# A change to a kernel

A Trainium2 kernel in raw Bass. Each change is traced through the code before it is run; then its result is given, and at the end why.

## The inputs

From the reference program:

~~~python
D_MODEL = 1024
BATCH = 1
SEQ = 256
DEPTH = 2
CHUNK = 64
MEM_LEN = 256
Q_BLOCK = 128
N_MIXERS = 2
DA_HEADS = 6
DA_HEAD_DIM = 64
DA_WIDTH = DA_HEADS * 2 * DA_HEAD_DIM
HG_HEADS = 6
HG_KEY_DIM = 128
HG_VAL_DIM = 128
HG_KEY_WIDTH = HG_HEADS * HG_KEY_DIM
HG_VAL_WIDTH = HG_HEADS * HG_VAL_DIM
MEM_HEADS = 4
MEM_HEAD_DIM = 64
MEM_WIDTH = MEM_HEADS * MEM_HEAD_DIM
MIX_WIDTH = DA_WIDTH + MEM_WIDTH
D_FF_DENSE = 2816
N_EXPERTS = 8
TOP_K = 2
D_FF_EXPERT = 3584
EPS = 1e-6
MASK_VALUE = -1e30
N_A = (DEPTH + 1) // 2
N_B = DEPTH // 2
F32 = jnp.float32
DEPTH_2 = 1
D_MIX = D_MODEL
GLA_HEADS = 4
GLA_DV = (D_MIX // 2) // GLA_HEADS
GLA_DK = GLA_DV // 2
GLA_GATE_RANK = 16
GLA_TAU = 16.0
GLA_CHUNK = 64
MOBA_HEADS = 8
MOBA_HD = (D_MIX - GLA_HEADS * GLA_DV) // MOBA_HEADS
MOBA_BLOCK = 256
MOBA_TOPK = 3
MOBA_QCHUNK = 8
REL_BUCKETS = 32
REL_MAX_DIST = 128
D_FF = 4 * D_MODEL
N_ADA = 6
GLA_QK_W = GLA_HEADS * GLA_DK
GLA_V_W = GLA_HEADS * GLA_DV
D_IN = sum(IN_WIDTHS)
def setup_inputs(seed=0):
    out = dict(first_inputs(seed))
    for name, value in second_inputs(seed + 1).items():
        if name != "x":
            out[name + "_2"] = value
    return out
def setup_inputs(seed=0):
    import zlib
    import numpy as np
    out = dict(_drawn_inputs(seed))
    spreads = {}
    factors = {'a_lam_k1': 3.059,
     'a_lam_q2': 3.217,
     'a_subln': 6.119,
     'a_mem_norm': 8.0,
     'b_norm_mix': 4.196,
     'b_out_norm': 8.0,
     'b_mem_norm': 8.0,
     'dense_norm': 4.298,
     'b_gla_gate_2': 3.188,
     'g_gla_out_2': 3.45,
     'moe_norm': 8.0}
    for name, (base, spread) in spreads.items():
        noise = np.random.default_rng([zlib.crc32(name.encode()), seed]).standard_normal(out[name].shape)
        drawn = base * np.exp(spread * noise) if base else spread * noise
        out[name] = __import__('jax').numpy.asarray(drawn.astype(out[name].dtype))
    for name, factor in factors.items():
        out[name] = (out[name] * factor).astype(out[name].dtype)
    return out
~~~

## The kernel

This version passes the check below. Parts that the changes do not touch are left out, as marked.

~~~python
from contextlib import ExitStack
import numpy as np
import concourse.bass as bass
from concourse import mybir
F32 = mybir.dt.float32
F32R = mybir.dt.float32r
BF16 = mybir.dt.bfloat16
I32 = mybir.dt.int32
U32 = mybir.dt.uint32
ALU = mybir.AluOpType
ACT = mybir.ActivationFunctionType
AX = mybir.AxisListType
P = 128
SEQ = 256
TILES = SEQ // P
D = 1024
KC = D // P
# ... lines 18 to 27 left out
EXPERTS = 8
# ... lines 29 to 46 left out
UNIT = 2048
# ... lines 48 to 52 left out
EXPERT_STEPS = FF_EXPERT // EHID
# ... lines 54 to 56 left out
C_IDENT, C_LATER, C_IOTA, C_TREE = 0, P, 2 * P, 3 * P
# ... lines 58 to 60 left out
C_ALL = C_BEFORE + EXPERTS * EXPERTS
# ... lines 62 to 78 left out
        at = (TILES - 1 - tile) * SEQ
# ... lines 80 to 109 left out
def program(nc, A, consts, buckets, out, semaphores, numbers, known, stages, capacity):
    ctx = ExitStack()
    def sb(name, shape, dt=F32, stack=ctx):
        return stack.enter_context(nc.sbuf_tensor(name, shape, dt))
    def semaphore(name):
# ... lines 115 to 117 left out
    def at(*label):
        if known is None:
            return semaphore("prep_dry"), 1
        name, n = known[label]
        return semaphore(name), n
    with ctx:
# ... lines 124 to 128 left out
        over = ExitStack()
        plain = sb("plain", [P, 2, KC * SEQ], F32, over)
# ... lines 131 to 133 left out
        con = sb("con", [P, C_ALL])
        mix = sb("mix", [P, TILES, D])
# ... lines 136 to 146 left out
        headsq = sb("headsq", [P, TILES * HG_HEADS])
        neg_lam = sb("neg_lam", [P, 4])
# ... lines 149 to 155 stand in the diff
        even2 = sb("even2", [P, 8])
        even = sb("even", [P, 32])
        ident = con[:, C_IDENT:C_IDENT + P]
        over = ExitStack()
# ... lines 160 to 169 left out
        slot_hi = sb("slot_hi", [P, 2, KC, P], F32R, over)
# ... lines 171 to 173 left out
        e_gated = sb("e_gated", [P, EHID], F32, over)
        slot_lo = sb("slot_lo", [P, 2, KC, P], F32R, over)
# ... lines 176 to 182 stand in the diff
        pairs_eq = sb("pairs_eq", [P, TILES, 64], F32, over)
        rank = sb("rank", [P, TILES, EXPERTS], F32, over)
# ... lines 185 to 189 left out
        token_row = sb("token_row", [P, EXPERTS], U32, over)
# ... lines 191 to 205 left out
        bank = [ctx.enter_context(nc.psum_tensor(f"bank{i}", [P, 512], F32)) for i in range(8)]
# ... lines 207 to 210 left out
        G = {}
# ... lines 212 to 231 left out
        ring = Ring("")
        more_ring = Ring("more_", G["experts"], RING)
        block_out = semaphore("block_out")
        dense_half = semaphore("dense_half")
        gain_in = [semaphore("gain_in0"), semaphore("gain_in1")]
        loaded = {n: semaphore(f"in_{n}") for n in
# ... lines 238 to 241 left out
        y_cleared = semaphore("y_cleared")
# ... lines 243 to 251 left out
        def scale_col(name, t):
# ... lines 253 to 258 stand in the diff
        block = ctx.enter_context(nc.Block())
        def wide(ap):
            return ap.rearrange("l (k p) n -> p (l k) n", p=P)
        W = {"kv_a": wide(A["a_w_mem_kv"]), "kv_b": wide(A["b_w_mem_kv"]), "a_in": wide(A["a_w_in"]),
# ... lines 263 to 280 left out
        def rel_places():
            return work[0:BUCKETS + 1, 0:8], work[0:BUCKETS + 1, 8:520], work[0:8, 520:1032]
# ... lines 283 to 423 left out
        pick = taken_a
        h_again = rows[:, :, :]
        def y_place(e, again):
            return y_dram.rearrange("(e two p) d -> p e two d", two=2, p=P)[:, bass.ds(e, 1), again, :].rearrange("p e d -> p (e d)")
# ... lines 428 to 436 left out
        class ExpertLoop(Loop):
            def __init__(self, name):
# ... lines 439 to 441 left out
                self.listed = semaphore(f"{name}_tokens_listed")
                self.rows_in = [semaphore(f"{name}_rows_in{i}") for i in range(2)]
                self.rows_turned = semaphore(f"{name}_rows_turned")
                self.slots_hi = semaphore(f"{name}_slots_hi")
                self.slots_lo = semaphore(f"{name}_slots_lo")
# ... lines 447 to 506 left out
        def _(sp):
            def load(R, g, rounds, src, split):
# ... lines 509 to 513 left out
                for n in range(2):
# ... lines 515 to 519 left out
                    sp.dma_start(d, c).then_inc(R.landed[g % RING], 16)
            def half(n):
# ... lines 522 to 529 left out
                return u.rearrange("p (k n) -> p k n", k=2)
            sp.dma_start(mix[:, :, :], A["mem"][0].rearrange("(t p) d -> p t d", p=P)).then_inc(loaded["mem"], 16)
# ... lines 532 to 540 stand in the diff
                        load_block(name, j)
            if have("dense"):
# ... lines 543 to 555 left out
            if have("experts"):
                def experts(R):
# ... lines 558 to 601 left out
        def _(pool):
# ... lines 603 to 626 left out
            relx, onehot, relout = rel_places()
            pool.memset(relx, 1.0).then_inc(S("relx"), 1)
            pool.wait_ge(*S.last())
            pool.dma_start(relx[0:BUCKETS, :], A["rel_bias_2"]).then_inc(loaded["rel"], 16)
            pool.dma_start(onehot, buckets).then_inc(loaded["rel"], 16)
            lam4 = lam_place()
            for n, name in enumerate(("a_lam_q1", "a_lam_q2", "a_lam_k1", "a_lam_k2")):
                pool.dma_start(lam4[:, n, :], A[name][0].partition_broadcast(P)).then_inc(loaded["lam"], 16)
            pool.dma_start(lb[:, 0, :], A["b_lb_logits"].rearrange("l (h p) -> p (l h)", p=P),
                           allow_slow_non_contiguous=True).then_inc(loaded["lb"], 16)
            pool.dma_start(b_gate[:, :], A["b_gla_gate_2"].rearrange("l (g p) -> p (l g)", p=P),
# ... lines 638 to 643 stand in the diff
            if have("diff"):
                load_gain()
            if have("experts"):
                pool.memset(y_zero[:, :], 0.0).then_inc(S("y zero"), 1)
# ... lines 648 to 655 stand in the diff
                load_gain()
# ... lines 657 to 664 stand in the diff
                load_gain()
                load_gain()
# ... lines 667 to 673 stand in the diff
                                            bass.IndirectOffsetOnAxis(ap=token_row[:, e:e + 1], axis=0))\
                        .then_inc(L.rows_in[e % 2], 16)
                def store(e):
                    pool.wait_ge(L.y_out, e + 2)
                    pool.dma_start(y_place(e, 0), y_rows[:, e % 2, :]).then_inc(L.y_stored, 16)
                    pool.wait_ge(L.y_stored, 16 * (e + 1))
                    pool.sem_inc(L.y_free, 1)
# ... lines 681 to 687 stand in the diff
                    if e + 3 < EXPERTS:
                        gather(e + 3)
                    store(e)
                pool.wait_ge(*at("route", "y_row"))
                pool.wait_ge(*at("experts run"))
# ... lines 693 to 697 left out
            if have("ada"):
                pool.wait_ge(*at("experts done"))
                for n in range(1, N_ADA // 2):
                    load_ada(pool, ada[:, 2 * n - 2:2 * n, :], n)
                pool.dma_start(w_gate[:, :], A["w_gla_gate_2"][0]).then_inc(loaded["wgate"], 16)
# ... lines 703 to 726 left out
        def flat(ap):
            return ap.rearrange("p a b -> p (a b)")
        NORM_BLOCKS = [(kc, t) for kc in range(KC) for t in range(TILES)]
        @block.scalar
        def _(act):
            S = Signals("scalar", semaphore, numbers)
            S.stage("prep")
            def split_hi(R, g, rounds, n=UNIT):
                u = g - R.first
                act.wait_ge(R.landed[g % RING], 32 * (u // RING + 1) + 32 * rounds)
                before = u - SPLIT + 1 + R.credit
                if before > 0:
                    act.wait_ge(R.hi_used, before + RING * rounds)
                    act.wait_ge(R.lo, before + RING * rounds)
                act.activation(w_hi[:, g % SPLIT, 0:n], raw[:, g % RING, 0:n], ACT.Copy).then_inc(R.hi, 1)
# ... lines 742 to 747 left out
            def squares(name, src, junk, ready):
                act.wait_ge(*ready)
                n = NORMS.index(name)
                act.activation(junk, src[:, 0, :], ACT.Square, accum_out=squares_of[:, n, 0:1]).then_inc(S(name, "squares"), 1)
# ... lines 752 to 781 left out
            def leave(name, j, dst, normed=None):
# ... lines 783 to 786 left out
                for t in range(TILES):
                    out_ = act.activation(dst[:, t, c:c + n], bank[2 * ((B[name] + j) % 3) + t][:, 0:n], ACT.Copy,
                                          scale=1.0 if normed is None else scale_col(normed, t))
                out_.then_inc(block_out, 1)
            def product(name, dst, meanwhile=None, behind=None, normed=None):
                for j, (c, n) in enumerate(COLS[name]):
                    for h in range(2 if j else 0):
                        split_hi(ring, G[name] + 2 * j + h, 0, 4 * n)
                    if j > 0 and dst is not None:
                        leave(name, j - 1, dst, normed)
                        if behind is not None:
                            behind(j - 1)
                if meanwhile is not None:
                    meanwhile()
                if dst is not None:
                    leave(name, len(COLS[name]) - 1, dst, normed)
# ... lines 803 to 866 left out
            def decayed_out(d):
# ... lines 868 to 875 left out
                for n, (t, h0, m) in enumerate(out_pieces(d)):
                    c = act.activation(mix[:, t, h0 * P:(h0 + m) * P], bank[n][:, 0:m * P], ACT.Copy)
# ... lines 878 to 883 stand in the diff
                           .then_inc(L.gated, 1)
# ... lines 885 to 904 left out
            def prepare():
                act.wait_ge(*at("lam sums"))
# ... lines 907 to 914 stand in the diff
                S.stage("memory")
                load_sqrt()
                act.wait_ge(loaded["first column"], 16)
# ... lines 918 to 924 left out
                act.wait_ge(loaded["columns"], 16 * (len(GAIN_COLS) - 1))
# ... lines 926 to 934 left out
                split_hi(ring, G["kv_b"] + 1, 0)
                squares("x", x, proj[:, 0, D:2 * D], (loaded["x"], 16))
                deviation("x")
# ... lines 938 to 943 stand in the diff
                split_hi(ring, G["a_in"] + 1, 0)
# ... lines 945 to 966 left out
            if have("dense"):
# ... lines 968 to 970 left out
                split_hi(ring, G["dense"], 0)
                load_sqrt()
                split_hi(ring, G["dense"] + 1, 0)
                squares("dense", x, mix[:, 0, :], at("a_out", "added", 1))
# ... lines 975 to 981 stand in the diff
            if have("b_in"):
# ... lines 983 to 991 left out
                def leave_b(j):
                    c, n = COLS["b_in"][j]
                    act.wait_ge(ring.used, G["b_in"] + 2 * j + 2)
                    if j == 0:
                        act.wait_ge(*at("b", "scale"))
# ... lines 997 to 1033 left out
            if have("b_out"):
                S.stage("b_out")
                turn_split("mix_b", G["b_out"])
                product("b_out", None)
# ... lines 1038 to 1049 stand in the diff
                act.activation(ratio[:, 1, :], ratio[:, 0, :], ACT.Exp).then_inc(S("route", "exp"), 1)
            if have("experts"):
                S.stage("experts")
                def experts(R, L, again):
# ... lines 1054 to 1059 left out
                    def hidden_hi(p, n):
                        act.wait_ge(L.turned, n)
                        act.activation(flat(e_hid_hi[:, :, :]), bank[2 * p][:, :], ACT.Copy).then_inc(L.hid_hi, 1)
                    def slots(buffer, n):
                        act.wait_ge(L.rows_turned, n)
                        for k in range(2):
                            c = act.activation(flat(slot_hi[:, buffer, 4 * k:4 * k + 4, :]), bank[6 + k][:, :], ACT.Copy)
                        c.then_inc(L.slots_hi, 1)
                    def y_leaves(buffer, g, rounds, e):
# ... lines 1069 to 1073 left out
                        if again:
                            act.wait_ge(L.y_out, e + 2)
                            act.dma_start(y_place(e, 1), y_rows[:, buffer, :]).then_inc(L.y_stored, 16)
                            act.wait_ge(L.y_stored, 16 * e + 16)
                            act.sem_inc(L.y_free, 1)
                    def first():
                        g = G["experts"]
# ... lines 1081 to 1089 stand in the diff
                        split_hi(R, FIRST_STEP, 0)
                        split_hi(R, FIRST_STEP + 1, 0)
                    def pair(d, last):
                        r = PAIR_STEPS * d
                        for j in range(PAIR_STEPS):
                            g, n = FIRST_STEP + RING * j, PAIR_STEPS * d + j + 1
                            p, half, step = j % 2, j // EXPERT_STEPS, j % EXPERT_STEPS
# ... lines 1097 to 1196 left out
        def _(dve):
            S = Signals("vector", semaphore, numbers)
            S.stage("prep")
            def f32(ap):
                return ap.bitcast(F32)
            def split_lo(R, g, rounds, n=UNIT):
                u = g - R.first
                dve.wait_ge(R.hi, u + 1 + R.credit + RING * rounds)
                before = u - SPLIT + 1 + R.credit
                if before > 0:
                    dve.wait_ge(R.used, before + RING * rounds)
                dve.tensor_tensor(w_lo[:, g % SPLIT, 0:n], raw[:, g % RING, 0:n], f32(w_hi[:, g % SPLIT, 0:n]),
                                  ALU.subtract).then_inc(R.lo, 1)
# ... lines 1210 to 1242 left out
            def squares(name, src, junk, ready):
                n = NORMS.index(name)
                dve.wait_ge(*ready)
                dve.tensor_tensor_reduce(junk, src[:, 1, :], src[:, 1, :], 1.0, 0.0, ALU.mult, ALU.add, squares_of[:, n, 1:2])\
                   .then_inc(S(name, "squares, second tile"), 1)
# ... lines 1248 to 1253 left out
            def inverse(name):
                n = NORMS.index(name)
                dve.wait_ge(*at(name, "deviation"))
                dve.reciprocal(scale_of[:, n, :], scale_of[:, n, :]).then_inc(S(name, "scale"), 1)
# ... lines 1258 to 1269 left out
            def biases(heads):
                for i in heads:
                    slope = 2.0 ** (-8.0 * (i + 1) / DA_HEADS)
                    o = dve.scalar_tensor_tensor(out=diff_bias(i), in0=con[:, C_DIST:C_DIST + SEEN], scalar=-slope,
                                                 in1=con[:, C_MASK:C_MASK + SEEN], op0=ALU.mult, op1=ALU.add)
                o.then_inc(S("diff biases", heads[-1]), 1)
# ... lines 1276 to 1323 left out
            def product(name, added, gate=None, behind=None, ahead=0):
                def add(j):
                    c, n = COLS[name][j]
                    dve.wait_ge(ring.used, G[name] + 2 * j + 2)
                    for t in range(TILES):
                        y = bank[2 * ((B[name] + j) % 3) + t][:, 0:n]
                        if gate is not None:
                            dve.tensor_tensor(mix[:, t, c:c + n], y, gate[:, c:c + n], ALU.mult).then_inc(S(), 1)
                            dve.wait_ge(*S.last())
                            y = mix[:, t, c:c + n]
                        o = dve.tensor_tensor(x[:, t, c:c + n], x[:, t, c:c + n], y, ALU.add)
                    o.then_inc(block_out, 1)
                    numbers[(name, "added", j)] = ("block_out", B[name] + j + 1)
                for j, (c, n) in enumerate(COLS[name]):
                    for h in range(0 if j >= ahead else 2, 2):
                        split_lo(ring, G[name] + 2 * j + h, 0, 4 * n)
                        if added and j > 0 and h == 0:
                            add(j - 1)
                    if behind is not None:
                        behind(j)
                if added:
                    add(len(COLS[name]) - 1)
# ... lines 1346 to 1450 left out
            def keep(d, level):
# ... lines 1452 to 1460 left out
                else:
                    half, n = P // 2, 1 << (level - 1)
# ... lines 1463 to 1478 left out
            def decays(d, level):
                n = 1 << (level - 1)
                before, after = (z.rearrange("p g (b two n) -> p (g b) two n", two=2, n=n) for z in (d.before, d.after))
# ... lines 1482 to 1497 left out
            def ada_sum(count):
                for n in range(ada_done[0], min(ada_done[0] + count, ADA_ROWS if have("ada") else 0)):
                    a, k = n // KC, n % KC
                    acc, c = work[:, a * D:(a + 1) * D], c_col[:, k:k + 1]
                    if n == 0:
                        dve.wait_ge(*at("ada", "c"))
                    dve.wait_ge(ada_in[n % ADA_BUFFERS], 16 * (n // ADA_BUFFERS + 1))
                    if k == 0:
                        dve.tensor_scalar(acc, ada_row(n), c, None, ALU.mult).then_inc(ada_ready, 1)
                    else:
                        dve.wait_ge(ada_ready, n)
                        dve.scalar_tensor_tensor(out=acc, in0=ada_row(n), scalar=c, in1=acc, op0=ALU.mult, op1=ALU.add)\
                           .then_inc(ada_ready, 1)
                    ada_done[0] = n + 1
            def mlp_round(R, L, g, rounds, step, nt, n):
# ... lines 1513 to 1515 left out
                        dve.scalar_tensor_tensor(out=hid[:, p, t, :], in0=bank[2 * p + t][:, HID:2 * HID], scalar=scale_col("dense", t),
                                                 in1=gated[:, p, t, :], op0=ALU.mult, op1=ALU.mult).then_inc(L.hidden, 1)
                def hidden_lo(p):
                    for t in range(nt):
                        dve.wait_ge(L.hid_hi, nt * (step + p) + t + 1)
                        dve.tensor_tensor(hid_lo[:, p, :, t * P:(t + 1) * P],
                                          bank[2 * p + t][:, 0:HID].rearrange("p (k s) -> p k s", k=2),
                                          f32(hid_hi[:, p, :, t * P:(t + 1) * P]), ALU.subtract).then_inc(L.hid_lo, 1)
                if n == 2:
                    split_lo(R, g, rounds)
# ... lines 1526 to 1532 stand in the diff
                    split_lo(R, g + 3, rounds)
                hidden_lo(0)
                if n == 2:
                    ada_sum(2)
                    split_lo(R, g + 4, rounds)
                    hidden(1)
                    split_lo(R, g + 5, rounds)
                    hidden_lo(1)
                    ada_sum(3)
# ... lines 1542 to 1581 left out
            if have("a_in"):
# ... lines 1583 to 1588 left out
                dve.wait_ge(loaded["lb"], 16)
                dve.tensor_tensor(lb[:, 1, :], lb[:, 0, :], lb[:, 0, :], ALU.subtract).then_inc(S("lb shifted"), 1)
                dve.wait_ge(*at("lam exp"))
                dve.tensor_tensor(neg_lam[:, 2:3], neg_lam[:, 1:2], neg_lam[:, 0:1], ALU.subtract).then_inc(S(), 1)
# ... lines 1593 to 1598 left out
                dve.wait_ge(*S.last())
                dve.tensor_tensor(lb[:, 2, :], lb[:, 1, :], lb[:, 1, :], ALU.subtract).then_inc(S(), 1)
# ... lines 1601 to 1610 stand in the diff
                dve.wait_ge(*at("diff biases", 5))
                maxima(a_items[0], diff_bias(0))
# ... lines 1613 to 1638 left out
            if have("a_out"):
# ... lines 1640 to 1647 left out
                product("a_out", True, behind=early_dense)
            if have("dense"):
                S.stage("dense")
                squares("dense", x, mix[:, 1, :], at("a_out", "added", 1))
# ... lines 1652 to 1659 stand in the diff
                for n in range(2):
                    c = slice(n * 512, (n + 1) * 512)
# ... lines 1662 to 1664 left out
                    o.then_inc(S("dense", "added", n), 1)
            if have("b_in"):
# ... lines 1667 to 1680 left out
                def inside(j):
                    if j == 0:
                        decayed_start(hgrn)
                    if j == 2:
                        for c in (0, 1, 4):
                            dve.wait_ge(*at("b_turn", "taken", c))
                            h0 = B_TURNS[c][3]
                            for h in range(h0, h0 + 2):
                                low, high = lb[:, 2, h:h + 1], lb[:, 3, h:h + 1]
# ... lines 1690 to 1756 left out
                head_scale("hgrn", 1, lambda h, t: t * HG_HEADS + h)
            if have("b_out"):
# ... lines 1759 to 1778 stand in the diff
                    l = logits[:, t, :]
                    other = l.unsqueeze(1).broadcast_to([P, EXPERTS, EXPERTS])
                    own = l.unsqueeze(2).broadcast_to([P, EXPERTS, EXPERTS])
# ... lines 1782 to 1787 left out
                dve.tensor_tensor(ratio[:, 0, :], best[:, :, 1], best[:, :, 0], ALU.subtract).then_inc(S("route", "gap"), 1)
# ... lines 1789 to 1796 left out
                dve.tensor_scalar(chosen[:, :, :], rank[:, :, :], 1.5, None, ALU.is_lt).then_inc(S("route", "chosen"), 1)
# ... lines 1798 to 1801 left out
                    h = dve.scalar_tensor_tensor(out=mix[:, t, :], in0=x[:, t, :], scalar=scale_col("moe", t), in1=g,
                                                 op0=ALU.mult, op1=ALU.mult)
# ... lines 1804 to 1817 left out
            def route_rest():
# ... lines 1819 to 1823 left out
                number = con[:, C_IOTA:C_IOTA + EXPERTS].unsqueeze(1).broadcast_to([P, TILES, EXPERTS])
# ... lines 1825 to 1845 left out
                dve.tensor_copy(y_row[:, :], flat(row_f[:, :, :])).then_inc(S("route", "y_row"), 1)
# ... lines 1847 to 1851 left out
                dve.tensor_tensor(ratio[:, 3, :], ratio[:, 1, :], ratio[:, 2, :], ALU.mult).then_inc(S("route", "shares"), 1)
            if have("experts"):
                S.stage("experts")
                def experts(R, L, again):
# ... lines 1856 to 1862 left out
                    def slots(buffer, n):
                        dve.wait_ge(L.slots_hi, n)
                        for k in range(2):
                            o = dve.tensor_tensor(flat(slot_lo[:, buffer, 4 * k:4 * k + 4, :]), bank[6 + k][:, :],
                                                  f32(flat(slot_hi[:, buffer, 4 * k:4 * k + 4, :])), ALU.subtract)
                        o.then_inc(L.slots_lo, 1)
                    iota = con[:, C_IOTA:C_IOTA + P]
                    def pick_tokens(e):
                        for t in range(TILES):
                            o = dve.tensor_scalar(pick[:, t, 0:P], iota, place[:, again, t, bass.ds(e, 1)], None, ALU.is_equal)
                        o.then_inc(L.picked, 1)
                    def first():
                        g = G["experts"]
                        pick_tokens(0)
                        if again:
                            split_lo(R, g, 0)
                            split_lo(R, g + 1, 0)
                            slots(0, 1)
                            split_lo(R, g + 2, 0)
# ... lines 1882 to 1901 stand in the diff
                    def pair(d, last):
                        r = PAIR_STEPS * d
                        for j in range(PAIR_STEPS):
                            g, n = FIRST_STEP + RING * j, PAIR_STEPS * d + j + 1
                            p, half, step = j % 2, j // EXPERT_STEPS, j % EXPERT_STEPS
# ... lines 1907 to 1932 left out
                scale = ada_first[:, 1, :]
# ... lines 1934 to 1942 left out
                    dve.tensor_tensor(mix[:, t, :], x[:, t, :], g, ALU.mult).then_inc(S("gained", t), 1)
# ... lines 1944 to 2031 left out
        def _(pe):
# ... lines 2033 to 2069 left out
            def turn_pair(tag, src, n, b):
                for i, (k, t) in enumerate(NORM_BLOCKS[4 * n:4 * n + 4]):
                    mm = pe.transpose(bank[b][:, i * P:(i + 1) * P], src[:, t, k * P:(k + 1) * P], ident)
                mm.then_inc(S(tag, "turned", n), 1)
            def run_idle(count, b):
                for _ in range(count):
                    pe.matmul(bank[b][:, :], zero[:, :], con[:, 0:SEQ].bitcast(BF16), start=True, stop=True, skip_group_check=True)
# ... lines 2077 to 2115 left out
            def product(name, tag, behind=None, inner=None, after=None):
                for j, (c, n) in enumerate(COLS[name]):
                    b = B[name] + j
                    if j > 0 and behind is not None:
                        behind(j - 1)
                    if b >= 3:
                        pe.wait_ge(block_out, b - 2)
                    for h in range(2):
                        if j == 0:
                            pe.wait_ge(*at(tag, "taken", 2 * h + 1))
                        consume(ring, G[name] + 2 * j + h, 0,
                                [(bank[2 * (b % 3) + t][:, 0:n], columns_terms(h, t, n), h == 0, h == 1) for t in range(TILES)],
                                inner=inner if j == 0 and h == 0 else None)
                        if after is not None:
                            after(j, h)
# ... lines 2131 to 2223 left out
            def seed(banks):
                for b in banks:
                    pe.matmul(bank[b][:, :], zero[:, :], con[:, 0:SEQ].bitcast(BF16), start=True, stop=False,
                              skip_group_check=True)
# ... lines 2228 to 2263 left out
            if have("memory"):
                S.stage("memory")
                pe.wait_ge(loaded["ident"], 16)
                pe.wait_ge(loaded["mem"], 16)
# ... lines 2268 to 2270 left out
                for _ in range(24):
                    pe.matmul(bank[0][:, 0:P], zero[:, :], zero[:, :], start=True, stop=True, skip_group_check=True)
                product("kv_a", "norm_kv_a")
                def turn_x(n0):
                    pe.wait_ge(loaded["x"], 16)
# ... lines 2276 to 2289 stand in the diff
                    early_turns("a_turn", "a_in", A_TURNS, j)
# ... lines 2291 to 2401 left out
            if have("b_out"):
                S.stage("b_out")
                turn_split("mix_b", mix, at("hgrn", "normed", 0), 14, 1,
                           later={1: at("hgrn", "normed", 1), 2: at("hgrn", "normed", 2), 3: at("mix_b")})
# ... lines 2406 to 2424 stand in the diff
                pe.wait_ge(loaded["con"], 16)
                pe.wait_ge(*at("zero"))
                later = con[:, C_LATER:C_LATER + P]
# ... lines 2428 to 2431 left out
                mm.then_inc(S("route", "order"), 1)
            if have("experts"):
                S.stage("experts")
                def experts(R, L, again):
# ... lines 2436 to 2445 left out
                    def down(h, n, g, rounds, first, last):
                        pe.wait_ge(L.hid_lo, n)
                        consume(R, g + h, rounds,
# ... lines 2449 to 2459 stand in the diff
                        pe.wait_ge(h_back, 16)
                        pe.wait_ge(L.picked, n)
                        for k in range(KC):
# ... lines 2463 to 2465 left out
                        mm.then_inc(L.rows_turned, 1)
                    def turn_rows(buffer, rows_in, n):
                        pe.wait_ge(L.rows_in[buffer], rows_in)
                        if n is not None:
                            pe.wait_ge(L.slots_lo, n)
                        for k in range(KC):
                            mm = pe.transpose(bank[6 + k // 4][:, k % 4 * P:(k % 4 + 1) * P],
                                              rows[:, buffer, k * P:(k + 1) * P], ident)
                        mm.then_inc(L.rows_turned, 1)
                    def first():
                        g = G["experts"]
# ... lines 2477 to 2492 stand in the diff
                            g, n = FIRST_STEP + RING * j, PAIR_STEPS * d + j + 1
                            p, half, step = j % 2, j // EXPERT_STEPS, j % EXPERT_STEPS
# ... lines 2495 to 2500 left out
                            if step == EXPERT_STEPS - 1:
                                pe.wait_ge(L.slots_hi, 2 * d + half + 2)
                                pe.wait_ge(L.slots_lo, 2 * d + half + 2)
# ... lines 2504 to 2507 left out
                            if step == 3 and not (last and half == 1):
                                if again:
# ... lines 2510 to 2516 stand in the diff
                                if step == 0 and h == 0:
                                    pe.wait_ge(L.y_out, 2 * d + half + 1)
# ... lines 2519 to 2605 left out
def build(nc, shapes, known=None, stages=STAGES, capacity=CAPACITY):
    A = {n: nc.dram_tensor(f"in_{n}", s, F32, kind="ExternalInput").ap() for n, s in shapes.items()}
# ... lines 2608 to 2624 left out
~~~

## The check

Each version is built for the chip and then run in the instruction-level simulator with its race detector on. The run must end, and the outputs must be finite and agree with the reference within bounds. A version can fail by a data race, a semaphore race, a deadlock, NaN or inf, wrong values, a read of memory that it has not written, or a refusal by the build. The simulator fills memory that was never written with NaN and refuses most reads of bytes that still belong to an earlier tile.

## Change 1, to the kernel above

~~~diff
--- before.py
+++ after.py
@@ -149,7 +149,8 @@
         lb = sb("lb", [P, 4, HG_HEADS])
         b_gate = sb("b_gate", [P, 2])
         flag = sb("flag", [P, 2], I32)
-        y_zero = sb("y_zero", [P, 512])
+        w_router = sb("w_router", [P, KC, EXPERTS])
+        y_zero = sb("y_zero", [P, 256])
         gain_col = sb("gain_col", [P, len(GAIN_COLS), KC])
         squares_of = sb("squares_of", [P, len(NORMS), TILES])
         scale_of = sb("scale_of", [P, len(NORMS), TILES])
@@ -176,7 +177,6 @@
         rows = sb("rows", [P, 2, D], F32, over)
         y_rows = sb("y_rows", [P, 2, D], F32, over)
         taken_a = sb("taken_a", [P, TILES, D], F32, over)
-        w_router = sb("w_router", [P, KC, EXPERTS], F32, over)
         logits = sb("logits", [P, TILES, EXPERTS], F32, over)
         best = sb("best", [P, TILES, 8], F32, over)
         pairs_gt = sb("pairs_gt", [P, TILES, 64], F32, over)
@@ -253,6 +253,8 @@
             return scale_of[:, NORMS.index(name), t:t + 1]
         def moe_xT(k):
             return plain[:, 0, k * SEQ:(k + 1) * SEQ]
+        def logits_rows():
+            return plain[0:EXPERTS, 1, 0:SEQ]
         def gain_at(name, k):
             n = GAIN_COLS.index(name)
             return gain_col[:, n, k:k + 1]
@@ -532,9 +534,9 @@
             sp.dma_start(con[:, 0:P], consts[:, 0:P]).then_inc(loaded["ident"], 16)
             if have("memory"):
                 load_block("kv_a", 0)
-            sp.dma_start(x[:, :, :], A["x"][0].rearrange("(t p) d -> p t d", p=P)).then_inc(loaded["x"], 16)
             if have("memory"):
                 load_block("kv_b", 0)
+            sp.dma_start(x[:, :, :], A["x"][0].rearrange("(t p) d -> p t d", p=P)).then_inc(loaded["x"], 16)
             for name in ("a_in", "a_out"):
                 if have(name):
                     for j in range(len(COLS[name])):
@@ -638,6 +640,8 @@
                            allow_slow_non_contiguous=True).then_inc(loaded["bgate"], 16)
             pool.dma_start(c_col[:, :], A["c_2"].rearrange("b (k p) -> p (b k)", p=P),
                            allow_slow_non_contiguous=True).then_inc(loaded["c"], 16)
+            pool.dma_start(w_router[:, :, :], A["moe_router"].rearrange("l (k p) e -> p (l k) e", p=P)).then_inc(loaded["router"], 16)
+            pool.wait_ge(block_out, 1)
             pool.dma_start(con[:, P:C_ALL], consts[:, P:C_ALL]).then_inc(loaded["con"], 16)
             pool.wait_ge(*at("rel rows"))
             pool.dma_start(rel_rows, relout).then_inc(rel_stored, 16)
@@ -648,8 +652,8 @@
                 pool.wait_ge(*S.last())
                 pool.wait_ge(block_out, B["a_in"] + 5)
                 for e in range(EXPERTS):
-                    pool.dma_start(y_place(e, 1).rearrange("p (a d) -> p a d", a=2),
-                                   y_zero[:, :].unsqueeze(1).broadcast_to([P, 2, 512])).then_inc(y_cleared, 16)
+                    pool.dma_start(y_place(e, 1).rearrange("p (a d) -> p a d", a=4),
+                                   y_zero[:, :].unsqueeze(1).broadcast_to([P, 4, 256])).then_inc(y_cleared, 16)
             if have("hgrn"):
                 if have("ada"):
                     ada_rows(pool)
@@ -657,8 +661,6 @@
                 tree_keys(pool, S, "hgrn")
             if have("route"):
                 load_gain()
-                pool.wait_ge(*at("b_out", "added", 1))
-                pool.dma_start(w_router[:, :, :], A["moe_router"].rearrange("l (k p) e -> p (l k) e", p=P)).then_inc(loaded["router"], 16)
                 pool.wait_ge(*at("norm_moe", "h"))
                 pool.dma_start(h_dram.rearrange("(t p) d -> p t d", p=P), mix[:, :, :]).then_inc(h_stored, 16)
             if have("ada"):
@@ -667,7 +669,7 @@
             if have("experts"):
                 L = expert_loop
                 def gather(e):
-                    pool.wait_ge(L.listed, 1 if e == 0 else 2)
+                    pool.wait_ge(L.listed, 1)
                     if e >= 2:
                         pool.wait_ge(L.rows_turned, e - 1)
                     pool.indirect_dma_start(rows[:, e % 2, :], None, h_dram,
@@ -681,7 +683,7 @@
                 pool.wait_ge(h_stored, 16)
                 pool.wait_ge(y_cleared, 16 * EXPERTS)
                 pool.sem_inc(L.y_free, 2)
-                for e in range(3):
+                for e in range(1, 3):
                     gather(e)
                 load_ada(pool, ada_first[:, :, :], 0)
                 for e in range(EXPERTS):
@@ -878,6 +880,8 @@
                 c.then_inc(S(d.tag, "out"), 1)
             def mlp_round(R, L, g, rounds, step, nt, n):
                 def silu(p):
+                    if n == 1:
+                        act.wait_ge(*at("dense", "scale"))
                     act.wait_ge(R.used, g - R.first + R.credit + 2 * p + 2 + RING * rounds)
                     for t in range(nt):
                         act.activation(gated[:, p, t, :], bank[2 * p + t][:, 0:HID], ACT.Silu, scale=scale_col("dense", t))\
@@ -907,8 +911,6 @@
                 act.activation(neg_lam[:, 0:2], neg_lam[:, 0:2], ACT.Exp).then_inc(S("lam exp"), 1)
                 act.wait_ge(*at("lb shifted"))
                 act.activation(lb[:, 1, :], lb[:, 1, :], ACT.Exp).then_inc(S("lb exp"), 1)
-                act.wait_ge(*at("rel product"))
-                act.activation(rel_places()[2], bank[0][0:8, :], ACT.Copy).then_inc(S("rel rows"), 1)
                 act.wait_ge(loaded["c"], 16)
                 act.activation(c_col[:, :], c_col[:, :], ACT.Silu).then_inc(S("ada", "c"), 1)
             if have("memory"):
@@ -938,6 +940,8 @@
                 for n in range(2):
                     gain_hi("norm_a", "x", n, "a_norm_mix", 4 + n)
                 split_hi(ring, G["a_in"], 0)
+                act.wait_ge(*at("rel product"))
+                act.activation(rel_places()[2], bank[0][0:8, :], ACT.Copy).then_inc(S("rel rows"), 1)
                 leave("kv_b", 0, kv[:, 1], "mem")
                 for n in range(2, 4):
                     gain_hi("norm_a", "x", n, "a_norm_mix", 4 + n)
@@ -975,7 +979,6 @@
                 for n in range(2, 4):
                     gain_hi("norm_dense", "dense", n, "dense_norm", 4 + n)
                 deviation("dense")
-                act.wait_ge(*at("dense", "scale"))
                 mlp_round(ring, dense_loop, G["dense"], 0, 0, TILES, 1)
                 repeat(act, DENSE_STEPS // 2,
                        lambda i: mlp_round(ring, dense_loop, G["dense"] + 3, i, 2 * i + 1, TILES, 2))
@@ -1038,12 +1041,17 @@
             if have("route"):
                 S.stage("route")
                 load_sqrt()
-                for n in range(3):
+                def gained(n):
                     act.wait_ge(*at("moe", "turned", n))
                     for k in range(2 * n, 2 * n + 2):
                         c = act.activation(moe_xT(k), bank[6 + n % 2][:, k % 2 * SEQ:(k % 2 + 1) * SEQ], ACT.Copy,
                                            scale=gain_at("moe_norm", k))
                     c.then_inc(S("norm_moe", "copied", n), 1)
+                gained(0)
+                gained(1)
+                for h in range(2):
+                    split_hi(ring, G["experts"] + h, 0)
+                gained(2)
                 squares("moe", x, mix[:, 0, :], at("b_out", "added", 1))
                 deviation("moe")
                 act.wait_ge(*at("route", "gap"))
@@ -1081,9 +1089,15 @@
                         act.sem_inc(L.y_out, 1)
                         if again:
                             act.sem_inc(L.y_free, 2)
-                        split_hi(R, g, 0)
-                        split_hi(R, g + 1, 0)
-                        slots(0, 1)
+                        if again:
+                            split_hi(R, g, 0)
+                            split_hi(R, g + 1, 0)
+                            slots(0, 1)
+                        else:
+                            act.wait_ge(*at("experts", "first rows"))
+                            act.activation(flat(slot_hi[:, 0, 0:4, :]), bank[6][:, :], ACT.Copy).then_inc(S("experts", "first slots"), 1)
+                            act.wait_ge(L.rows_turned, 1)
+                            act.activation(flat(slot_hi[:, 0, 4:8, :]), bank[7][:, :], ACT.Copy).then_inc(L.slots_hi, 1)
                         split_hi(R, g + 2, 0)
                         split_hi(R, g + 3, 0)
                         silu(0, g + 3, 0, 1)
@@ -1526,12 +1540,14 @@
                 ada_sum(2)
                 if n == 2:
                     split_lo(R, g + 1, rounds)
-                ada_sum(2)
+                    ada_sum(2)
                 split_lo(R, g + 2, rounds)
                 hidden(0)
                 if n == 2:
                     split_lo(R, g + 3, rounds)
                 hidden_lo(0)
+                if n == 1:
+                    ada_sum(1)
                 if n == 2:
                     ada_sum(2)
                     split_lo(R, g + 4, rounds)
@@ -1601,10 +1617,10 @@
                 dve.wait_ge(*S.last())
                 dve.tensor_scalar(lb[:, 3, :], lb[:, 2, :], -1.0, 1.0, ALU.mult, ALU.add).then_inc(S(), 1)
                 def behind(j):
-                    if j == 1:
+                    if j == 2:
                         dve.wait_ge(loaded["con"], 16)
-                    if j in (1, 2):
-                        biases(range(3 * j - 3, 3 * j))
+                    if j in (2, 3):
+                        biases(range(3 * j - 6, 3 * j - 3))
                 product("a_in", False, behind=behind, ahead=1)
             if have("diff"):
                 S.stage("diff")
@@ -1652,8 +1668,8 @@
                 variance("dense")
                 for n in range(2, 4):
                     gain_lo("norm_dense", n, "dense_norm", 4 + n)
+                inverse("dense")
                 split_lo(ring, G["dense"] + 1, 0)
-                inverse("dense")
                 mlp_round(ring, dense_loop, G["dense"], 0, 0, TILES, 1)
                 for i in range(DENSE_STEPS // 2):
                     mlp_round(ring, dense_loop, G["dense"] + 3, i, 2 * i + 1, TILES, 2)
@@ -1759,20 +1775,22 @@
                 S.also("mix_b")
                 S.stage("b_out")
                 turn_split("mix_b")
-                product("b_out", True)
+                product("b_out", True, behind=lambda j: split_lo(ring, G["experts"], 0) if j == 1 else None)
             if have("route"):
                 S.stage("route")
+                squares("moe", x, mix[:, 1, :], at("b_out", "added", 1))
                 dve.wait_ge(*at("moe", "turned", 3))
                 for k in range(6, 8):
                     o = dve.tensor_scalar(moe_xT(k), bank[7][:, k % 2 * SEQ:(k % 2 + 1) * SEQ], gain_at("moe_norm", k), None, ALU.mult)
                 o.then_inc(S("norm_moe", "copied", 3), 1)
-                squares("moe", x, mix[:, 1, :], at("b_out", "added", 1))
                 variance("moe")
                 inverse("moe")
                 dve.wait_ge(*at("moe", "scale"))
+                dve.wait_ge(*at("route", "rows"))
+                dve.tensor_copy(logits_rows(), bank[0][0:EXPERTS, 0:SEQ]).then_inc(S("route", "rows out"), 1)
                 dve.wait_ge(*at("route", "logits"))
                 for t in range(TILES):
-                    o = dve.tensor_scalar(logits[:, t, :], bank[2 * t][:, 0:EXPERTS], scale_col("moe", t), None, ALU.mult)
+                    o = dve.tensor_scalar(logits[:, t, :], bank[1][:, t * EXPERTS:(t + 1) * EXPERTS], scale_col("moe", t), None, ALU.mult)
                 o.then_inc(S(), 1)
                 dve.wait_ge(*S.last())
                 for t in range(TILES):
@@ -1882,20 +1900,22 @@
                             split_lo(R, g + 3, 0)
                             hidden(0, 1)
                             return
-                        dve.wait_ge(L.named, 1)
-                        dve.tensor_copy(token_row[:, 0:1], bank[2][:, 0:1]).then_inc(L.listed, 1)
                         for t in range(TILES):
                             o = dve.tensor_tensor(pick[:, t, P:EXPERTS * P].rearrange("p (e s) -> p e s", e=EXPERTS - 1),
                                                   iota.unsqueeze(1).broadcast_to([P, EXPERTS - 1, P]),
                                                   place[:, 0, t, 1:EXPERTS].unsqueeze(2).broadcast_to([P, EXPERTS - 1, P]),
                                                   ALU.is_equal)
                         o.then_inc(L.picked, 1)
-                        split_lo(R, g, 0)
                         split_lo(R, g + 1, 0)
-                        slots(0, 1)
-                        dve.wait_ge(L.named, 2)
+                        dve.wait_ge(*at("experts", "first slots"))
+                        dve.tensor_tensor(flat(slot_lo[:, 0, 0:4, :]), bank[6][:, :], f32(flat(slot_hi[:, 0, 0:4, :])), ALU.subtract)\
+                           .then_inc(S("experts", "first slots, low"), 1)
+                        dve.wait_ge(L.slots_hi, 1)
+                        dve.tensor_tensor(flat(slot_lo[:, 0, 4:8, :]), bank[7][:, :], f32(flat(slot_hi[:, 0, 4:8, :])), ALU.subtract)\
+                           .then_inc(L.slots_lo, 1)
+                        split_lo(R, g + 2, 0)
+                        dve.wait_ge(L.named, 1)
                         dve.tensor_copy(token_row[:, 1:EXPERTS], bank[3][:, 1:EXPERTS]).then_inc(L.listed, 1)
-                        split_lo(R, g + 2, 0)
                         split_lo(R, g + 3, 0)
                         hidden(0, 1)
                         route_rest()
@@ -2276,14 +2296,17 @@
                     for n in range(n0, n0 + 2):
                         pe.wait_ge(*at("norm_kv_b", "taken", n))
                         turn_pair("x", x, n, 4 + n)
-                product("kv_b", "norm_kv_b", after=lambda j, h: turn_x(0) if h == 0 else None)
+                def behind_b(j, h):
+                    if h == 0:
+                        turn_x(0)
+                        relx, onehot, _ = rel_places()
+                        pe.wait_ge(loaded["rel"], 32)
+                        pe.wait_ge(*at("relx"))
+                        pe.wait_ge(block_out, 1)
+                        pe.matmul(bank[0][0:8, :], relx, onehot, start=True, stop=True).then_inc(S("rel product"), 1)
+                product("kv_b", "norm_kv_b", after=behind_b)
             if have("a_in"):
                 S.stage("a_in")
-                relx, onehot, _ = rel_places()
-                pe.wait_ge(loaded["rel"], 32)
-                pe.wait_ge(*at("relx"))
-                pe.wait_ge(block_out, 1)
-                pe.matmul(bank[0][0:8, :], relx, onehot, start=True, stop=True).then_inc(S("rel product"), 1)
                 def behind(j):
                     if j == 0:
                         pe.wait_ge(*at("rel rows"))
@@ -2406,19 +2429,24 @@
                 product("b_out", "mix_b", after=early_x("b_out", "moe"))
             if have("route"):
                 S.stage("route")
-                pe.wait_ge(loaded["router"], 16)
-                for n in range(2, 4):
-                    if n == 2:
-                        pe.wait_ge(*at("b_out", "added", 1))
-                    pe.wait_ge(*at("norm_moe", "copied", n - 2))
-                    turn_pair("moe", x, n, 4 + n)
-                for k0 in (0, 4):
+                def route_products(k0):
                     for n in range(k0 // 2, k0 // 2 + 2):
                         pe.wait_ge(*at("norm_moe", "copied", n))
-                    for t in range(TILES):
-                        for k in range(k0, k0 + 4):
-                            mm = pe.matmul(bank[2 * t][:, 0:EXPERTS], moe_xT(k)[:, t * P:(t + 1) * P], w_router[:, k, :],
-                                           start=(k == 0), stop=(k == KC - 1), skip_group_check=True)
+                    for k in range(k0, k0 + 4):
+                        mm = pe.matmul(bank[0][0:EXPERTS, 0:SEQ], w_router[:, k, :], moe_xT(k), start=(k == 0), stop=(k == KC - 1),
+                                       skip_group_check=True)
+                    if k0 > 0:
+                        mm.then_inc(S("route", "rows"), 1)
+                pe.wait_ge(loaded["router"], 16)
+                route_products(0)
+                pe.wait_ge(*at("b_out", "added", 1))
+                for n in range(2, 4):
+                    turn_pair("moe", x, n, 4 + n)
+                route_products(4)
+                pe.wait_ge(*at("route", "rows out"))
+                for t in range(TILES):
+                    mm = pe.transpose(bank[1][:, t * EXPERTS:(t + 1) * EXPERTS], logits_rows()[:, t * P:(t + 1) * P],
+                                      con[0:EXPERTS, C_IDENT:C_IDENT + EXPERTS])
                 mm.then_inc(S("route", "logits"), 1)
                 run_idle(9, 3)
                 pe.wait_ge(*at("route", "chosen"))
@@ -2449,11 +2477,11 @@
                                 [(bank[4 + c][:, :], [(e_hid_hi[:, 2 * h + k, :], e_hid_lo[:, 2 * h + k, :], k * D + c * 512, 512)
                                                       for k in range(2)], first and h == 0, last and h == 1) for c in range(2)])
                     def name_tokens(first, end):
-                        pe.wait_ge(L.picked, 1 if first == 0 else 2)
+                        pe.wait_ge(L.picked, 2)
                         for e in range(first, end):
                             for t in range(TILES):
                                 number = con[:, C_DIST + (TILES - 1 - t) * SEQ:C_DIST + (TILES - 1 - t) * SEQ + 1]
-                                mm = pe.matmul(bank[2 if e == 0 else 3][:, e:e + 1], pick[:, t, e * P:(e + 1) * P], number,
+                                mm = pe.matmul(bank[3][:, e:e + 1], pick[:, t, e * P:(e + 1) * P], number,
                                                start=(t == 0), stop=(t == 1))
                         mm.then_inc(L.named, 1)
                     def gather_rows(n):
@@ -2477,16 +2505,26 @@
                         if again:
                             gather_rows(1)
                         else:
-                            name_tokens(0, 1)
-                            run_idle(8, 4)
-                            name_tokens(1, EXPERTS)
-                            turn_rows(0, 16, None)
-                        pe.wait_ge(L.slots_hi, 1)
-                        pe.wait_ge(L.slots_lo, 1)
+                            run_idle(3, 4)
+                            pe.wait_ge(*at("norm_moe", "h"))
+                            pe.wait_ge(L.picked, 1)
+                            for k in range(KC):
+                                for t in range(TILES):
+                                    mm = pe.matmul(bank[6 + k // 4][:, k % 4 * P:(k % 4 + 1) * P], mix[:, t, k * P:(k + 1) * P],
+                                                   pick[:, t, 0:P], start=(t == 0), stop=(t == 1))
+                                if k == 3:
+                                    mm.then_inc(S("experts", "first rows"), 1)
+                            mm.then_inc(L.rows_turned, 1)
+                            pe.wait_ge(*at("experts", "first slots, low"))
                         for h in range(4):
+                            if h == (0 if again else 2):
+                                pe.wait_ge(L.slots_hi, 1)
+                                pe.wait_ge(L.slots_lo, 1)
                             up(0, 0, h, g, 0)
+                            if not again and h == 1:
+                                name_tokens(1, EXPERTS)
                         if not again:
-                            pe.wait_ge(L.listed, 2)
+                            pe.wait_ge(L.listed, 1)
                     def pair(d, last):
                         r = PAIR_STEPS * d
                         for j in range(PAIR_STEPS):
@@ -2510,7 +2548,7 @@
                                     pe.wait_ge(L.slots_lo, 2 * d + half + 1)
                                     gather_rows(2 * d + half + 2)
                                 else:
-                                    turn_rows(1 - half, 16 * d + 16 * (half + 1), 2 * d + half + 1)
+                                    turn_rows(1 - half, 16 * d + 16, 2 * d + half + 1)
                             for h in (2, 3):
                                 up(1 - p, buffer, h, g, r)
                             for h in range(2):
~~~

### Trace

1. The hunks in order.
- Allocation: `w_router` (256 B per partition) leaves the `over` stack, and `y_zero` shrinks from 2048 to 1024 B.
- `logits_rows()` names `plain[0:8, 1, 0:256]`.
- SP: the `x` load moves behind `kv_b`.
- Pool: router load moved early; `con` load behind `block_out` 1; `y_zero` broadcast by 4; `gather(0)` gone; `listed` always awaited at 1.
- Act: dense scale wait moves into `silu`; "rel rows" moves; `gained` interleaves with two expert splits; first slots are copied by halves.
- DVE: `ada_sum` counts; biases at j 2, 3; `inverse("dense")` earlier; `split_lo(experts, 0)` inside b_out; router rows copied out; first slots by halves; one listing.
- PE: rel product inside kv_b; router product as [8, 256] in bank 0, then transposes into bank 1; expert 0's rows by matmul into banks 6 and 7; name wait at `picked` 2; `rows_in` count.

2. Space falls: +256 B and −1024 B outside `over`. `w_router` no longer aliases first-stage buffers, so its early load overwrites none of them. PE still has `pe.wait_ge(loaded["router"], 16)`. The 4 × 256 broadcast equals the 1024 columns of one `y_place` row.

3. Does delaying `con` starve a reader or form a cycle? Pool waits for `block_out` 1, the kv_a copy by Act. kv_a uses the identity columns, loaded separately by SP. `run_idle` reads `con[:, 0:SEQ].bitcast(BF16)`: 256 BF16 values are 128 fp32 columns, again only the identity. The first visible bias work is at j=2 behind `dve.wait_ge(loaded["con"], 16)`; j=2 gives `range(0, 3)` and j=3 `range(3, 6)`, so "diff biases", 5 still exists.

4. The rel product writes bank 0 during kv_b. From `rel rows` guarding a_in j=1 and `2 * ((B + j) % 3) + t`, kv_a is block 0 (banks 0, 1), kv_b block 1 (2, 3), and a_in starts at block 2 (4, 5). `pe.wait_ge(block_out, 1)` frees bank 0. Act copies it before `leave("kv_b", 0, ...)`, and PE's `behind(0)` waits for "rel rows" before block 3 uses bank 0. PE's remaining kv_b half does not wait for that copy, so no cycle appears.

5. Dense: the n=1 silu waits for "scale" before the first scaled activation, which covers later Act activations. DVE now issues `inverse` before `split_lo(dense + 1)`. Its deviation comes from Act after both high splits, and nothing on Act up to that deviation waits on the delayed low split. Ada rows: the first round adds 2 + 1 = 3; a pair adds 2 + 2 + 2 + 3 = 9. With 2816 hidden columns in steps of 256 there would be 11 steps, giving 3 + 5 × 9 = 48 = N_ADA × KC. The step constant is left out, but 48 rows suffice.

6. b_out on DVE: for j=1, `behind` issues `split_lo(ring, G["experts"], 0)` before `add(1)`. It needs Act's high split, which follows `gained(0)` and `gained(1)`. Those need turned 0 and 1, columns 0:512 of x, available after `add(0)` at j=1, h=0. PE reaches them through `early_x`, without `added` 1. PE then waits for copied 0 and 1 and `added` 1. The visible chain runs forward. The SP gates for these landed units are left out.

7. PE now calls `route_products(0)` before `pe.wait_ge(*at("b_out", "added", 1))`. Does bank 0 still hold b_out's second block? a_in has five blocks by `B["a_in"] + 5`, and a_out two, so b_in starts at block 9. If b_in had five blocks, b_out would be 14 and 15, and block 15 sits in banks 0 and 1: the `start=True` product would clobber it unordered. With seven, b_out is 16 and 17, in banks 2 to 5, and bank 0 is free. The line that gives b_in's columns is left out. No printed line fixes its width, so this remains the main open risk.

8. Router shapes: `w_router[:, k, :]` is [128, 8] and `moe_xT(k)` [128, 256], so `lhsT.T @ rhs` is [8, 256], one group over k 0 to 7. Turns in banks 6 and 7 between the halves do not touch bank 0's bits; the Trainium skill's PSUM page confines a first matmul's clearing to its own bank and quadrants. Bank 6 is free for turn 2 since copied 0 was awaited, and bank 7 since copied 1 was.

9. DVE copies the rows after "rows"; PE transposes after "rows out" using an 8 × 8 identity, output [128, 8] at columns 0 and 8 of bank 1. "rows out" follows DVE's `add(1)`, so bank 1 is drained in either block layout. `logits` is written after the transposes signal. `plain` row 1 is written by `tensor_copy` before the first read, on the same partitions 0 to 7.

10. Moving `squares("moe")` ahead of the copy retains its `added` 1 wait. Its junk half of `mix` has already been turned for b_out, and `h` overwrites it later. Copied 3 still precedes the second router half.

11. Expert 0: PE waits for `norm_moe`, "h" and `picked` 1, set by `pick_tokens(0)`. Each matmul is mix [tokens, 128 features] transposed against pick [tokens, 128 slots], which is already the feature-by-slot layout the row transpose gave. Each two-term group ends before the next starts in that bank, so clearing bits loses no sum. "first rows" signals after k=3, while PE continues in bank 7; Act reads bank 6 only. Act reads bank 7 after `rows_turned` 1.

12. Low halves: DVE waits for "first slots", subtracts bank 6, then waits for `slots_hi` 1 for bank 7. Act and DVE reads are ordered per bank. PE runs `up` h=0 and 1 after "first slots, low", presumably on k 0 to 3 (the body of `up` is left out), and waits for both full signals at h=2. Units g and g+1 have high splits in route; low g is in b_out and low g+1 precedes the slots.

13. Tokens: `picked` reaches 2 before DVE's slot work, so PE's `name_tokens(1, 8)` is not cyclic. It writes bank 3 columns 1 to 7; DVE reads just those after `named` 1 and makes `listed` 1. Column 0 of `token_row` has neither writer nor gather. DVE's g+2 split precedes the listing and can need only earlier uses, which PE has issued before naming.

14. Row counts: expert 1 raises `rows_in[1]` to 16, expert 2 `rows_in[0]` to 16, expert 3 `rows_in[1]` to 32. PE at d=0 waits for 16 for both; at d=1, experts 3 and 4, for 32; at d=3, half 0, expert 7, for 64, the fourth on buffer 1. `gather(2)` still waits for `rows_turned` 1. The new PE read of `mix` is ordered by "h"; the h-store also only reads, and the visible rewrite comes after the expert loop.

15. Weighing: counts, shapes, halves and the moved waits agree. The riskiest access is bank 0 in `route_products(0)`, a data race if b_in spans five blocks and harmless if seven; no printed line closes it. The expert reads of banks 6 and 7 close on "first rows" and `rows_turned` 1. With no fault established by printed lines, the forecast is a narrow pass, with a PSUM race as the alternative.

Verdict before the run: it passes the check (chance of passing: 59 in 100).

### Result

The version passed the check. It also gave the right result on a Trainium2 chip.

## Why change 1 passed

A near version deadlocked:

~~~text
DeadlockException: Deadlock detected!
simulate(): machine quiescent with 52 timeline(s) still parked — deadlock:
  core 0 I-12126: parked on SemWait { wait: SyncWait { sync_type: semaphore, id: 145, ant_name: Some("ada_ready"), wait_mode: sem_ge_imm, wait_value: Some(48), wait_reg: None }, receive_overhead_ns: 29 }
  core 0 I-256: parked on SemWait { wait: SyncWait { sync_type: semaphore, id: 107, ant_name: Some("lo_ready"), wait_mode: sem_ge_imm, wait_value: Some(52), wait_reg: None }, receive_overhead_ns: 0 }
[cut]
~~~

From that version to this one:

~~~diff
--- before.py
+++ after.py
@@ -1547,4 +1547,6 @@
                     split_lo(R, g + 3, rounds)
                 hidden_lo(0)
+                if n == 1:
+                    ada_sum(1)
                 if n == 2:
                     ada_sum(2)
~~~

`ada_sum` advances `ada_done[0]` only where it is called, and the rows number 48 (`N_ADA` × `D // P` = 6 × 8). The printed calls of `mlp_round` give 2 rows before the branches at n = 1, plus 1 from the added `if n == 1:` / `ada_sum(1)`. Each n = 2 round gives 2 + 2 + 2 + 3 = 9. With five pairs that makes 3 + 45 = 48 exactly, with no spare.

Without those two lines the sum is 2 + 45 = 47, so nothing makes the 48th increment of `ada_ready`. The near version's message shows this: I-12126 is parked on `ada_ready` at 48. The lines that differ are exactly this call. The second wait, I-256 on `lo_ready` at 52, is likely downstream: a later low split that the stuck queue never issues. The message does not name the engines.

Five pairs is not printed, since `DENSE_STEPS` is left out. It follows from 2816 hidden columns if the step is 256, and the message fits it. The deciding rule comes from the code and is confirmed by the message: where each increment is 1, as on `ada_ready`, a wait needs as many increments as its value.

The trace in hindsight. Step 5 decided the nearest risk: it counted 3 + 5 × 9 = 48, resting on a left-out step constant that the near run supports. Step 3 is false in "256 BF16 values are 128 fp32 columns, again only the identity". `con[:, 0:SEQ]` is sliced before `.bitcast(BF16)`, so it covers 256 fp32 columns, or 512 BF16 values, and includes `C_LATER` columns from the delayed load. The route stage's `run_idle(9, 3)` comes before the `pe.wait_ge(loaded["con"], 16)` printed in that stage, so that wait does not cover it; it is ordered at least through DVE, which waits for `loaded["con"]` in a_in, ahead of the "added", 1 of b_out that PE awaits. Earlier uses are left out. Step 7 left bank 0 open because b_in's width is not printed; the clean race-detector run settles that in the simulator. Steps 6 and 12 also rest partly on left-out lines.

To carry over. When a change moves or drops calls that hand out a fixed number of work items across loop rounds, sum the calls over the first round and all later ones, and compare with the final value awaited. Ask whether a cap in the old total hid spare calls.
